# A change to a kernel

A Trainium2 kernel in raw Bass. Each change is traced through the code before it is run; then its result is given, and at the end why.

## The inputs

From the reference program:

~~~python
D_MODEL = 1024
BATCH = 1
SEQ = 512
DEPTH = 2
DEC_BATCH = 1
DEC_SEQ = 32
PAST_LEN = 512
CHUNK = 64
N_RET_HEADS = 4
RET_DK = 128
RET_DV = 256
RET_ROPE_THETA = 10000.0
N_DIFF_HEADS = 8
DIFF_HD = 64
DIFF_ROT = DIFF_HD // 4
ROPE_THETA = 500000.0
Q_BLOCK = 128
D_FF = 2816
CONV_W = 3
EPS = 1e-6
RET_QK = N_RET_HEADS * RET_DK
RET_V = N_RET_HEADS * RET_DV
DIFF_W = N_DIFF_HEADS * 2 * DIFF_HD
SPLITS = (RET_QK, RET_QK, RET_V, RET_V, DIFF_W, DIFF_W, DIFF_W, D_MODEL, D_MODEL)
IN_W = sum(SPLITS)
kernel_name = 'hybrid_retention_diffattn_streaming_step'
_drawn_inputs = setup_inputs
def setup_inputs(seed: int = 0) -> dict:
    key = jax.random.key(seed)
    ks = jax.random.split(key, 24)
    def nrm(k, shape, scale):
        return jax.random.normal(k, shape, jnp.float32) * scale
    return {
        'x_prompt': nrm(ks[0], (BATCH, SEQ, D_MODEL), 1.0),
        'x_sample': nrm(ks[1], (DEC_BATCH, DEC_SEQ, D_MODEL), 1.0),
        'cache_k': nrm(ks[2], (DEPTH, DEC_BATCH, PAST_LEN, N_DIFF_HEADS, 2 * DIFF_HD), 1.0),
        'cache_v': nrm(ks[3], (DEPTH, DEC_BATCH, PAST_LEN, N_DIFF_HEADS, 2 * DIFF_HD), 1.0),
        'state_ret': nrm(ks[4], (DEPTH, DEC_BATCH, N_RET_HEADS, RET_DK, RET_DV), 0.5),
        'state_conv': nrm(ks[5], (DEPTH, DEC_BATCH, CONV_W - 1, 2 * D_FF), 1.0),
        'norm1_g': 1.0 + nrm(ks[6], (DEPTH, D_MODEL), 0.05),
        'w_in': nrm(ks[7], (DEPTH, D_MODEL, IN_W), D_MODEL ** -0.5),
        'ret_norm_g': 1.0 + nrm(ks[8], (DEPTH, RET_DV), 0.05),
        'q_norm_g': 1.0 + nrm(ks[9], (DEPTH, DIFF_HD), 0.05),
        'k_norm_g': 1.0 + nrm(ks[10], (DEPTH, DIFF_HD), 0.05),
        'lambda_q1': nrm(ks[11], (DEPTH, DIFF_HD), 0.1),
        'lambda_k1': nrm(ks[12], (DEPTH, DIFF_HD), 0.1),
        'lambda_q2': nrm(ks[13], (DEPTH, DIFF_HD), 0.1),
        'lambda_k2': nrm(ks[14], (DEPTH, DIFF_HD), 0.1),
        'diff_norm_g': 1.0 + nrm(ks[15], (DEPTH, 2 * DIFF_HD), 0.05),
        'w_branch_a': nrm(ks[16], (DEPTH, RET_V, D_MODEL), RET_V ** -0.5),
        'w_branch_b': nrm(ks[17], (DEPTH, DIFF_W, D_MODEL), DIFF_W ** -0.5),
        'w_out': nrm(ks[18], (DEPTH, D_MODEL, D_MODEL), D_MODEL ** -0.5),
        'norm2_g': 1.0 + nrm(ks[19], (DEPTH, D_MODEL), 0.05),
        'w_up': nrm(ks[20], (DEPTH, D_MODEL, 2 * D_FF), D_MODEL ** -0.5),
        'conv_w': nrm(ks[21], (DEPTH, CONV_W, 2 * D_FF), CONV_W ** -0.5),
        'conv_b': nrm(ks[22], (DEPTH, 2 * D_FF), 0.02),
        'w_down': nrm(ks[23], (DEPTH, D_FF, D_MODEL), D_FF ** -0.5),
    }
def setup_inputs(seed=0):
    import zlib
    import numpy as np
    out = dict(_drawn_inputs(seed))
    spreads = {}
    factors = {'conv_b': 2.787}
    for name, (base, spread) in spreads.items():
        noise = np.random.default_rng([zlib.crc32(name.encode()), seed]).standard_normal(out[name].shape)
        drawn = base * np.exp(spread * noise) if base else spread * noise
        out[name] = __import__('jax').numpy.asarray(drawn.astype(out[name].dtype))
    for name, factor in factors.items():
        out[name] = (out[name] * factor).astype(out[name].dtype)
    return out
~~~

## The kernel

This version passes the check below. Parts that the changes do not touch are left out, as marked.

~~~python
from contextlib import ExitStack
import numpy as np
import concourse.bass as bass
from concourse import mybir
F32 = mybir.dt.float32
F32R = mybir.dt.float32r
ALU = mybir.AluOpType
ACT = mybir.ActivationFunctionType
AX = mybir.AxisListType.X
ds = bass.ds
P = 128
DEPTH = 2
# ... lines 13 to 17 left out
HALF = TOK // 2
NT = SEQ // P
TILES = NT + 1
ROWS = [P] * NT + [DEC]
RET_HEADS, RET_DK, RET_DV = 4, 128, 256
DIFF_HEADS, DIFF_HD, DIFF_ROT = 8, 64, 16
HW = 2 * DIFF_HD
# ... lines 25 to 28 left out
UC = 256
# ... lines 30 to 37 left out
ORDER = [("S", 1), ("D", 4), ("R", 1), ("M", 1), ("F", 1), ("G", 1)]
# ... lines 39 to 67 left out
class Counts:
# ... lines 69 to 79 left out
    def layer(self, sem):
        return sum(self.per.get(name, {}).get(sem, 0) * times for name, times in ORDER)
class Stream:
# ... lines 83 to 111 left out
    def at(self, sem, key=None, k=None):
        if k is None:
            k = self.known.keys[(self.phase, sem, key)] if self.known else 1
        k = max(k, self.waited.get(sem, k))
        self.waited[sem] = k
        if self.known is None:
            return self.handles(sem), 1
        c = self.known
        if self.phase == "P":
            return self.handles(sem), k
        value = c.per.get("P", {}).get(sem, 0) + k
        if self.phase == "end":
            return self.handles(sem), value + DEPTH * c.layer(sem)
        value += c.start(self.phase).get(sem, 0)
        if c.layer(sem):
            value = self.layer * c.layer(sem) + value
        each = c.per.get(self.phase, {}).get(sem, 0)
        if self.index is not None and each:
            value = self.index * each + value
        return self.handles(sem), value
    def own(self):
        sem, k = self.last or (self.step, self.here.get(self.step, 0))
        return self.at(sem, k=k)
    def up(self, sem, key=None, n=1):
        self.here[sem] = self.here.get(sem, 0) + n
        if key is not None and self.first():
            assert (self.phase, sem, key) not in self.seen.keys, (self.phase, sem, key)
            self.seen.keys[(self.phase, sem, key)] = self.here[sem]
        if n == 1:
            self.last = (sem, self.here[sem])
        return self.handles(sem), n
    def note(self, sem, key):
        if self.first():
            self.seen.keys[(self.phase, sem, key)] = self.here[sem]
    def prime(self, sem, n):
        self.e.sem_inc(self.handles(sem), n)
        self.here[sem] = self.here.get(sem, 0) + n
def program(nc, A, known):
# ... lines 150 to 152 left out
    with ctx:
        def sem(name):
# ... lines 155 to 178 left out
        at = 0
# ... lines 180 to 192 left out
        par = sb("par", [P, DEPTH, NVEC + 12 * FT + 2 * DIFF_HD])
# ... lines 194 to 202 left out
        ss = sb("ss", [P, 60])
        ms = sb("ms", [P, 60])
# ... lines 205 to 213 left out
        rawq = sb("rawq", [P, TILES, UC], F32, base)
        rk = rawq
        with ExitStack() as s:
# ... lines 217 to 230 left out
            sums = sb("sums", [P, 2, 2], F32, s)
# ... lines 232 to 250 left out
            up = sb("up", [P, 2, 2, GP + 2], F32, s)
# ... lines 252 to 257 left out
        BANK = dict(mm0=0, mm1=512, s0=1024, s0b=1536, s1=2048, s1b=2560, t=3072, o=3584)
        UP_BANKS = (("s0", "s1", "s0b", "s1b"), ("mm0", "mm1", "t", "o"))
        M_BANKS = ("mm0", "mm1", "t", "o")
        D_BANKS = dict(k=("mm0", "mm1", "o", "mm0", "t"), v=("mm1", "mm0", "mm1", "mm0", "o"))
        TILE_ORDER = (NT,) + tuple(range(NT))
        S_BANKS = ("o", "s0", "s1", "s0b", "s1b")
        def down_bank(n):
            return ("mm0", "mm1", "t")[(n + 2) % 3]
        def pv(bank, rows, n, off=0):
            return ps[0:rows, BANK[bank] + off:BANK[bank] + off + n]
        UNITS = dict(S=1, D=4, R=11, M=16, F=FB + KC, G=FB + KC)
        FIRST = dict(S=0, D=1, R=17, M=28, F=44, G=55)
        LEN = dict(S=[UNIT], D=[UNIT] * 4, R=[UNIT] * 11, M=[UNIT] * 16, F=[UNIT] * FB + [DU] * KC, G=[UNIT] * FB + [DU] * KC)
        def units(phase, l, i):
            def wide(k):
                return UNIT, A["w_units"][ds(l, 1), ds(k, 1), :, :].rearrange("a b p n -> p (a b n)")
            if phase == "D":
# ... lines 275 to 282 left out
        def slot(phase, j):
            return (j + (phase in ("D", "R", "G"))) % 2
# ... lines 285 to 293 left out
        def kv_store(S, e, l, i, name, buf):
            dst = A[f"new_{name}_prompt"][ds(l, 1), 0, :, ds(i * 2, 2), :].rearrange("a (c p) h d -> p (a c) h d", p=P)
            e.dma_start(dst, buf[:, 0:NT, :].rearrange("p c (h d) -> p c h d", h=2)).then_inc(*S.up("kv_out", (name, 0), n=16))
            dst = A[f"new_{name}_sample"][ds(l, 1), 0, :, ds(i * 2, 2), :].rearrange("a s h d -> s a h d")
            e.dma_start(dst, buf[0:DEC, NT:TILES, :].rearrange("p c (h d) -> p c h d", h=2)).then_inc(
                *S.up("kv_out", (name, 4), n=16))
        def sync_program(S):
            e = S.e
            def load_unit(phase, j, what):
                e.wait_ge(*S.at("w_ready", k=2 * j - 4))
                if phase == "D" and j == 1:
                    e.wait_ge(*S.at("mm_ready", k=-NT if S.index else 0))
                if phase == "D" and j > 1:
# ... lines 307 to 322 left out
            e.dma_start(prob[:, :, 0:4 * DIFF_HD], A["lambdas"]).then_inc(*S.up("lambdas", "in", n=16))
            for l in S.layers():
                for phase, _ in ORDER:
                    for i in S.bodies(phase):
# ... lines 327 to 332 left out
                        if phase == "D":
# ... lines 334 to 372 left out
            e.wait_ge(*S.at("st_out0", k=0))
            e.wait_ge(*S.at("st_out1", k=0))
            e.wait_ge(*S.at("cs_out", k=0))
            e.wait_ge(*S.at("w_ready", k=0))
        def pool_program(S):
            e = S.e
            def lo(phase, j, parts=(0, 1)):
                n = prep_len(phase, j)
                s = slot(phase, j)
                for part in parts:
                    a, b = part * n // 2, (part + 1) * n // 2
                    e.wait_ge(*S.at("hi_ready", ("hi", j, part) if phase == "P" else None, None if phase == "P" else 2 * j - 1 + part))
                    e.tensor_tensor(wlo[:, s, a:b], raw[:, s, a:b], whi[:, s, a:b].bitcast(F32), ALU.subtract).then_inc(
                        *S.up("w_ready", ("lo", j, part)))
            def power(n, key, at=0):
                e.wait_ge(*S.at("dve_step", ("ms", key)))
                e.tensor_tensor(rstd[:, at:at + n], ms[:, at:at + n], mhalf[:, at:at + n], ALU.pow).then_inc(
                    *S.up("pool_step", ("rstd", key)))
            def norm_power(bank):
                e.wait_ge(*S.at(f"dve_free_{bank}", "mean"))
                e.tensor_tensor(rs1[:, :], ms5[:, :], mhalf[:, 0:TILES], ALU.pow).then_inc(*S.up("rs_ready", "rstd"))
            S.prime("w_ready", 4)
            S.prime("pool_step", 1)
            e.memset(mhalf[:, :], -0.5).then_inc(*S.up("pool_step"))
            e.memset(one[:, :], 1.0).then_inc(*S.up("pool_step", "one"))
            lo("P", 0)
# ... lines 399 to 405 stand in the diff
                    e.memset(rawk[:, NT, :], 0.0).then_inc(*S.up("pool_step"))
                    e.memset(odif[:, NT, :], 0.0).then_inc(*S.up("pool_step"))
                    e.memset(nmax[:, :, :], 0.0).then_inc(*S.up("pool_step"))
# ... lines 409 to 416 stand in the diff
                    lo("D", 3)
                    lo("D", 4)
                for _ in S.bodies("R"):
                    for j in range(1, UNITS["R"] + 1):
                        lo("R", j)
                        if j % 3 == 2:
                            h = j // 3
                            e.wait_ge(*S.at("dve_step", ("ms", "ret", h)))
                            e.tensor_tensor(rsr[:, :], msr[:, :], mhalf[:, 0:TILES], ALU.pow).then_inc(*S.up("pool_step", ("rstd", "ret", h)))
                for _ in S.bodies("M"):
                    lo("M", 1)
                    lo("M", 2)
                    power(20, "dif0", 0)
                    power(20, "dif1", 20)
                    for j in range(3, 17):
                        lo("M", j)
                for _ in S.bodies("F"):
                    lo("F", 1)
                    norm_power("t")
                    for j in range(2, UNITS["F"] + 1):
                        lo("F", j)
                for _ in S.bodies("G"):
                    for j in range(1, UNITS["G"] + 1):
                        lo("G", j)
        def pe_program(S):
# ... lines 442 to 469 left out
            def t_tile(j, col, half, X, act=0, dve=0, bank=None, chunk=None, last=None, first=False):
# ... lines 471 to 474 left out
                for c in range(KC):
                    w0 = c * UC + col * P
                    hi, lo = (X[:, c, v, half * HALF:(half + 1) * HALF] for v in (0, 1))
# ... lines 478 to 483 left out
                    e.matmul(out, wh, lo, start=False, stop=False)
# ... lines 485 to 487 left out
            def stats(bank):
                acquire(bank, dve=2)
                e.wait_ge(*S.at("acc_ready", k=0))
                blocks = [(m, m * P, (m + 1) * P) for m in range(NT)] + [(NT, SEQ - DEC, TOK), (NT, SEQ, TOK)]
                for m, a, b in blocks:
                    ins = e.matmul(pv(bank, b - a, 1, m), acc[:, a:b], one[:, :], start=True, stop=True)
                ins.then_inc(*S.up("st_ready", "stats"))
# ... lines 495 to 511 left out
            def n_tile(j, m, X, act=0, dve=0, chunk=None, bank=None):
                bank = bank or mm_bank()
                acquire(bank, act, dve)
                if m < NT:
                    out = pv(bank, P, UC)
                    for c in range(KC):
                        hi, lo = (X[:, c, v, m * P:(m + 1) * P] for v in (0, 1))
# ... lines 519 to 525 left out
                        ins = e.matmul(out, lo, wh, start=False, stop=(c == KC - 1))
# ... lines 527 to 551 left out
            for _ in S.layers():
                for _ in S.bodies("S"):
                    start()
                    for c in range(KC):
                        weights(0, c)
                        for m in range(NT):
                            if m in (0, 2):
                                half_ready(c, m // 2)
                            out = pv(S_BANKS[m], P, UC)
                            hi, lo = (hl1[:, c, v, m * P:(m + 1) * P] for v in (0, 1))
                            wh, wl = (w[:, 0, c * UC:(c + 1) * UC] for w in (whi, wlo))
                            e.matmul(out, hi, wh, start=(c == 0), stop=False)
                            e.matmul(out, hi, wl, start=False, stop=False)
# ... lines 565 to 573 stand in the diff
                    n_unit(0, hl1, banks=D_BANKS["k"])
                    def cached_keys(hh):
                        e.wait_ge(*S.at(f"cache_k{hh}", "in"))
                        acquire("t", act=1)
                        for c in range(NT):
# ... lines 579 to 585 stand in the diff
                                feature_transposes(lambda m: rawq[0:ROWS[m], m, hh * P:(hh + 1) * P], f"s{hh}", ("q", hh), 1, 0)
                    n_unit(1, hl1, after=queries, banks=D_BANKS["v"])
                    cached_keys(0)
                    filled = [0, None]
                    def fill(n):
                        for kind, t, c in FILL[filled[0]:filled[0] + n]:
                            u = 2 if kind == "g" else 3
                            if kind == "s":
                                raw_here(u)
                            elif t == 0:
                                weights(u, c)
                            if c == 0 or kind == "s":
                                filled[1] = mm_bank()
                                acquire(filled[1], act=1, dve=int(kind == "s"))
                            bank, s = filled[1], slot("D", u)
                            if kind == "g":
                                out = pv(bank, P, HALF)
                                w0 = c * UC + (t // 2) * P
                                hi, lo = (hl1[:, c, v, (t % 2) * HALF:(t % 2 + 1) * HALF] for v in (0, 1))
                                wh, wl = whi[:, s, w0:w0 + P], wlo[:, s, w0:w0 + P]
                                e.matmul(out, wh, hi, start=(c == 0), stop=False)
                                e.matmul(out, wh, lo, start=False, stop=False)
                                ins = e.matmul(out, wl, hi, start=False, stop=(c == KC - 1))
                                keys = [("T", 2, t // 2, t % 2)] + ([("end", 2)] if t == 3 else [])
                            elif kind == "q":
                                out = pv(bank, P, UC)
                                hi, lo = (hl1[:, c, v, t * P:(t + 1) * P] for v in (0, 1))
# ... lines 613 to 615 left out
                                ins = e.matmul(out, lo, wh, start=False, stop=(c == KC - 1))
# ... lines 617 to 629 left out
                    def scores(n):
                        hh, ib = steps[n]
                        bank = f"s{n % 2}"
                        if ib < NT:
# ... lines 634 to 640 left out
                            for c in range(2):
                                rows = slice(c * DIFF_HD, (c + 1) * DIFF_HD)
# ... lines 643 to 764 left out
                for _ in S.bodies("M"):
# ... lines 766 to 779 left out
                    def ret_ready(c, half):
                        if c == 0:
                            e.wait_ge(*S.at("dve_free_s1", ("lo", "ret", KC - 3)))
                        if c == KC - 2:
                            e.wait_ge(*S.at("dve_free_s0", ("lo", "ret", KC - 2)))
                        if c == KC - 1:
                            e.wait_ge(*S.at("dve_free_s1", ("lo", "ret", KC - 1)))
# ... lines 787 to 793 left out
                    def dif_ready(c, half):
                        if c == 0:
                            e.wait_ge(*S.at("dve_free_s1", ("lo", "dif", KC - 3)))
                        if c == KC - 2:
                            e.wait_ge(*S.at("dve_free_s0", ("lo", "dif", KC - 2)))
                        if c == KC - 1:
                            e.wait_ge(*S.at("dve_free_s1", ("lo", "dif", KC - 1)))
                    for u in range(4):
                        t_unit(8 + u, hl1, dve=1, chunk=dif_ready if u == 0 else None)
                    def merged(c, half):
                        if c == 0:
                            e.wait_ge(*S.at("dve_step", ("lo", "mer", 10, 3)))
                        if c >= KC - 2:
                            e.wait_ge(*S.at("dve_step", ("lo", "mer", 11, 2 * (c - KC + 2) + half)))
                    for u in range(4):
                        t_unit(12 + u, hl2, dve=1, chunk=merged if u == 0 else None)
                def feed_forward(phase):
                    start()
                    for j in range(FB):
                        for t in range(4):
                            t_tile(j, 1 - t // 2, t % 2, hl1, dve=1 + t % 2, bank=UP_BANKS[j % 2][t], last=(t == 3), first=(t == 0),
                                   chunk=half_ready if phase == "F" and j == 0 and t < 2 else None)
                            if phase == "F" and j == 0 and t == 0:
                                stats("t")
                            if phase == "F" and j == 0 and t == 2:
                                spread("mm0", "mm1")
# ... lines 820 to 825 left out
                    def down(u, half, k0, k1):
                        n = 2 * u + half
                        s = slot(phase, FB + u)
                        a, width = half * HALF, HALF + 2 * half
                        out = pv(down_bank(n), P, width)
                        if k0 == 0:
                            acquire(down_bank(n), dve=1 + half)
                        for k in range(k0, k1):
# ... lines 834 to 836 left out
                            hi, lo = (act[:, k, v, a:a + width] for v in (0, 1))
                            e.matmul(out, wh, hi, start=(k == 0), stop=False)
                            e.matmul(out, wh, lo, start=False, stop=False)
# ... lines 840 to 872 left out
        def act_program(S):
# ... lines 874 to 935 left out
            for l in S.layers():
                for _ in S.bodies("S"):
# ... lines 938 to 940 left out
                    for m in range(NT):
                        e.wait_ge(*S.at("mm_ready", ("N", 0, m)))
                        e.activation(rawq[:, m, :], pv(S_BANKS[m], P, UC), ACT.Copy, scale=rs1[:, m:m + 1]).then_inc(
# ... lines 944 to 947 left out
                for p in S.bodies("D"):
                    def square(buf, name):
                        e.wait_ge(*S.own())
                        e.activation(prob[:, :, :].rearrange("p a b -> p (a b)")[:, 0:TILES * UC],
                                     buf[:, :, :].rearrange("p a b -> p (a b)"), ACT.Square).then_inc(
                                         *S.up("act_step", key=("sq", name)))
                    for s in ("dve_step", "dve_free_o", "kv_out", "o_ready", "t_ready", "dve_free_mm1", "dve_free_s1b",
                              "act_free_mm0", "act_free_mm1", "act_free_t", "act_free_o", "act_free_s0", "act_free_s1"):
                        e.wait_ge(*S.at(s, k=0))
                    square(rawq, "q")
                    prev = None
                    for u, (name, buf) in enumerate((("k", rawk), ("v", vd))):
                        if u == 1:
                            e.wait_ge(*S.at("dve_free_t", ("rest", "k")))
                            e.wait_ge(*S.at("dve_step", ("ss", "q")))
                            square(rawk, "k")
                            hi("D", 2, 0)
                            hi("D", 2, 1)
                        for m in TILE_ORDER:
                            bank = D_BANKS[name][m]
                            if m == 0 and u == 0:
                                hi("D", 1, 0)
                                hi("D", 1, 1)
                            if m < NT:
                                e.wait_ge(*S.at("mm_ready", ("N", u, m)))
                                e.activation(buf[:, m, :], pv(bank, P, UC), ACT.Copy, scale=rs1[:, m:m + 1]).then_inc(
                                    *S.up(f"act_free_{bank}", (name, m)))
# ... lines 975 to 981 stand in the diff
                                    e.activation(qdT[:, hh, :], pv(f"s{hh}", P, TOK), ACT.Copy,
                                                 scale=DIFF_HD ** -0.5).then_inc(*S.up(f"act_free_s{hh}", ("q", hh)))
                                for c in range(2):
                                    rows = slice(c * DIFF_HD, (c + 1) * DIFF_HD)
                                    e.wait_ge(*S.own())
                                    e.activation(qs[rows, :, c * DEC:(c + 1) * DEC], qdT[rows, :, SEQ:TOK], ACT.Copy).then_inc(
                                        *S.up("act_step", key=("qs", c)))
                    e.wait_ge(*S.at("t_ready", ("kc", 0)))
                    e.activation(kcT[:, :], pv("t", P, PAST), ACT.Copy).then_inc(*S.up("act_free_t", ("kc", 0)))
                    cache_load(S, e, l, p, 1, "k")
                    def take_filled(n):
                        for kind, tt in filled_at(n):
                            if (kind, tt) == ("g", 1):
                                hi("D", 3, 0)
                                hi("D", 3, 1)
                            if kind == "g":
# ... lines 998 to 1002 left out
                                if tt == 3:
                                    hi("D", 4, 0)
                                    hi("D", 4, 1)
                            elif kind == "q":
# ... lines 1007 to 1010 left out
                                e.activation(rawq[:, tt, :], pv(bank, P, UC), ACT.Copy, scale=rs1[:, tt:tt + 1]).then_inc(
                                    *S.up(f"act_free_{bank}", ("q'", tt)))
                            else:
                                rest_copy("mm1", ("N", 3, NT), prev)
                    steps = [(hh, ib) for hh in range(2) for ib in range(TILES)]
                    def exps(n):
# ... lines 1017 to 1022 left out
                        if ib < NT:
                            k = (ib + 1) * P
                            for c in range(2):
                                src = pv(f"s{b}", P, k, c * 512)
                                dst = prob[:, b, c * 512:c * 512 + k]
                                i = e.activation(dst, src, ACT.Exp, bias=nmax[:, b, c:c + 1], accum_out=sums[:, b, c:c + 1])
# ... lines 1029 to 1032 left out
                        else:
                            e.activation(prob[0:2 * DEC, b, 0:TOK], pv(f"s{b}", 2 * DEC, TOK), ACT.Exp,
                                            bias=nmax[0:2 * DEC, b, 0:1], accum_out=sums[0:2 * DEC, b, 0:1]).then_inc(
# ... lines 1036 to 1086 left out
                for _ in S.bodies("R"):
# ... lines 1088 to 1098 left out
                    for hh in range(RET_HEADS):
                        for u, buf in ((0, rk), (1, vr), (2, gs)):
                            if hh == 0 and u == 0:
                                continue
                            for m in TILE_ORDER:
# ... lines 1104 to 1118 left out
                                if m < NT:
# ... lines 1120 to 1124 left out
                                    else:
                                        e.activation(buf[:, m, :], pv(bank, P, UC), ACT.Copy, scale=rs1[:, m:m + 1]).then_inc(
# ... lines 1127 to 1315 left out
                            norm_square(c, part)
                for _ in S.bodies("F"):
                    feed_forward("F")
                for _ in S.bodies("G"):
                    feed_forward("G")
        def squares(S, e, hh, ib):
            r = ROWS[ib]
            bank = "to"[ib % 2]
            key = ("o", hh, ib) if ib < NT else ("os", hh)
            e.wait_ge(*S.at(f"dve_free_{bank}", key))
            e.wait_ge(*S.own())
            e.activation(acc[0:r, 0:RET_DV], pv(bank, r, RET_DV), ACT.Square, accum_out=ssr[0:r, ib, hh:hh + 1]).then_inc(
                *S.up(f"act_free_{bank}", key))
        def dve_program(S):
            e = S.e
            def mean(n, width, key, at=0, sums=None):
                e.wait_ge(*S.own())
                e.tensor_scalar(ms[:, at:at + n], ss[:, at:at + n] if sums is None else sums, 1.0 / width, EPS, ALU.mult, ALU.add).then_inc(
                    *S.up("dve_step", key=("ms", key)))
            def norm_mean(bank):
                e.wait_ge(*S.at("st_ready", "stats"))
                e.wait_ge(*S.own())
                e.tensor_scalar(ms5[:, 0:NT], pv(bank, P, NT), 1.0 / D_MODEL, EPS, ALU.mult, ALU.add).then_inc(
                    *S.up(f"dve_free_{bank}"))
                e.tensor_scalar(ms5[0:2 * DEC, NT:TILES], pv(bank, 2 * DEC, 1, NT), 1.0 / D_MODEL, EPS, ALU.mult, ALU.add).then_inc(
                    *S.up(f"dve_free_{bank}", "mean"))
            def spread_copy(bank, scale):
                e.wait_ge(*S.at("s_ready", "spread"))
                e.wait_ge(*S.own())
                e.tensor_scalar(spread_rstd[:, :], pv(bank, P, TOK), scale, None, ALU.mult).then_inc(
                    *S.up(f"dve_free_{bank}", "spread"))
            def norm_lo(c, part, g):
                h = span(part)
                e.wait_ge(*S.at("h_hi", ("hi", c, part)))
                e.wait_ge(*S.own())
                e.scalar_tensor_tensor(out=hl1[:, c, 1, h], in0=x[:, c, h], scalar=g, in1=hl1[:, c, 0, h].bitcast(F32),
                                       op0=ALU.mult, op1=ALU.subtract).then_inc(*S.up("h_lo", ("lo", c, part)))
            def norm_sum(c, part):
                e.wait_ge(*S.at("sq_ready", ("sq", c, part)))
                e.wait_ge(*S.own())
                e.tensor_tensor(acc[:, :], acc[:, :], sq[:, c % 2, :], ALU.add).then_inc(*S.up("acc_ready", ("acc", c)))
            def normed_samples():
                e.wait_ge(*S.own())
                e.tensor_tensor(xs[:, :, :], hl1[:, :, 0, SEQ:TOK].bitcast(F32), hl1[:, :, 1, SEQ:TOK].bitcast(F32), ALU.add).then_inc(
                    *S.up("xs_ready", "xs"))
            def norm_behind(n, g, sums):
                if n == 2 * KC - 1:
                    norm_lo(KC - 1, 1, g(KC - 1))
                    if sums:
                        norm_sum(KC - 1, 1)
                elif n >= 2 and n % 2 == 0:
                    norm_lo(n // 2 - 1, None, g(n // 2 - 1))
                    if n > 2 and sums:
# ... lines 1369 to 1374 left out
            e.memset(ss[:, :], 1.0).then_inc(*S.up("dve_step"))
# ... lines 1376 to 1385 left out
            for l in range(DEPTH):
                v = prob[:, l, 0:4 * DIFF_HD].rearrange("p (a b) -> p a b", a=4)
                e.wait_ge(*S.own())
                e.tensor_tensor(v[:, 0:2, :], v[:, 0:2, :], v[:, 2:4, :], ALU.mult).then_inc(*S.up("dve_step"))
                e.wait_ge(*S.own())
                e.tensor_reduce(lam_sum[:, 2 * l:2 * l + 2], v[:, 0:2, :], AX, ALU.add).then_inc(*S.up("lam_ready"))
            for l in S.layers():
                def sample_sum(buf, bank, key, *name):
                    e.wait_ge(*S.at(f"act_free_{bank}", ("rest",) + key))
                    for g in (2, 3):
                        e.wait_ge(*S.own())
                        e.scalar_tensor_tensor(out=rest[:, :], in0=ps[g * DEC:(g + 1) * DEC, BANK[bank]:BANK[bank] + UC],
                                               scalar=rs1[0:DEC, NT:TILES], in1=rest[:, :], op0=ALU.mult, op1=ALU.add).then_inc(
                                                   *S.up("dve_step"))
                    e.wait_ge(*S.own())
                    e.scalar_tensor_tensor(out=buf, in0=pv(bank, DEC, UC), scalar=rs1[0:DEC, NT:TILES], in1=rest[:, 0:UC],
                                           op0=ALU.mult, op1=ALU.add).then_inc(*S.up(f"dve_free_{bank}", ("rest",) + name))
                def layer_lambda(l):
                    e.wait_ge(*S.at("tables", k=0))
                    e.wait_ge(*S.at("params", k=0))
                    e.wait_ge(*S.at("act_step", "lexp"))
                    e.wait_ge(*S.own())
                    e.tensor_tensor(lam[:, l:l + 1], lam_exp[:, 2 * l + 1:2 * l + 2], lam_exp[:, 2 * l:2 * l + 1], ALU.subtract).then_inc(
                        *S.up("dve_step"))
                    e.wait_ge(*S.own())
                    e.tensor_tensor(lam[:, l:l + 1], lam[:, l:l + 1], lamc[:, l:l + 1], ALU.subtract).then_inc(*S.up("dve_step"))
                    e.wait_ge(*S.own())
                    e.memset(sgn[0:DEC, l:l + 1], 1.0).then_inc(*S.up("dve_step"))
                    e.wait_ge(*S.own())
                    e.tensor_copy(sgn[DEC:2 * DEC, l:l + 1], lam[0:DEC, l:l + 1]).then_inc(*S.up("dve_step"))
# ... lines 1416 to 1422 stand in the diff
                    e.tensor_scalar(hr[:, :], rs1[:, :], 0.5, None, ALU.mult).then_inc(*S.up("dve_step"))
                    layer_lambda(l)
                for p in S.bodies("D"):
                    lreg = l
                    e.wait_ge(*S.at("pool_step", k=0))
                    def qk_sums(name):
                        e.wait_ge(*S.at("act_step", ("sq", name)))
                        e.wait_ge(*S.own())
# ... lines 1431 to 1437 stand in the diff
                        e.tensor_tensor(b3, b3, rstd[:, 0:20].unsqueeze(2).broadcast_to([P, 20, DIFF_HD]), ALU.mult).then_inc(
                            *S.up("dve_step"))
# ... lines 1440 to 1445 stand in the diff
                        t1, t2 = (rt[:, k, :].rearrange("p (m h d) -> p m h d", m=TILES, h=4) for k in (0, 1))
                        e.wait_ge(*S.own())
                        e.tensor_tensor(t1, x2, s, ALU.mult).then_inc(*S.up("dve_step"))
                        e.wait_ge(*S.own())
                        e.tensor_tensor(t2, x1, s, ALU.mult).then_inc(*S.up("dve_step"))
                        e.wait_ge(*S.own())
                        e.tensor_tensor(x1, x1, c, ALU.mult).then_inc(*S.up("dve_step"))
                        e.wait_ge(*S.own())
                        e.tensor_tensor(x2, x2, c, ALU.mult).then_inc(*S.up("dve_step"))
                        e.wait_ge(*S.own())
                        e.tensor_tensor(x1, x1, t1, ALU.subtract).then_inc(*S.up("dve_step"))
                        e.wait_ge(*S.own())
# ... lines 1458 to 1465 stand in the diff
                    def maxes(n):
                        hh, ib = steps[n]
                        b = n % 2
                        e.wait_ge(*S.at("s_ready", ("s", n)))
                        if n >= 2:
                            e.wait_ge(*S.at("act_free_s%d" % b, ("exp", n - 2)))
                        if ib < NT:
                            k = (ib + 1) * P
                            v = pv(f"s{b}", P, 1024).rearrange("p (c n) -> p c n", c=2)
                            e.wait_ge(*S.own())
                            e.memset(v[0:CHUNK, :, k - CHUNK:k], NEG).then_inc(*S.up("dve_step"))
                            e.wait_ge(*S.own())
                            e.tensor_reduce(nmax[:, b, :], v[:, :, 0:k], AX, ALU.max, negate=True).then_inc(
                                *S.up("dve_step", key=("max", n)))
                        else:
                            e.wait_ge(*S.own())
                            e.tensor_reduce(nmax[0:2 * DEC, b, 0:1], pv(f"s{b}", 2 * DEC, TOK), AX, ALU.max, negate=True).then_inc(
                                *S.up("dve_step", key=("max", n)))
                    def combine(n):
# ... lines 1485 to 1490 left out
                        if ib < NT:
                            k = (ib + 1) * P
                            e.reciprocal(rinv[:, n % 4, 0:2], sums[:, b, :]).then_inc(*S.up("dve_step"))
                            e.wait_ge(*S.own())
                            e.scalar_tensor_tensor(out=rinv[:, n % 4, 2:3], in0=sums[:, b, 0:1], scalar=lam[:, ds(lreg, 1)], in1=rinv[:, n % 4, 1:2], op0=ALU.mult, op1=ALU.mult).then_inc(
                                *S.up("dve_step"))
                            e.wait_ge(*S.own())
                            e.scalar_tensor_tensor(out=prob[:, b, 0:k], in0=prob[:, b, 512:512 + k], scalar=rinv[:, n % 4, 2:3], in1=prob[:, b, 0:k], op0=ALU.mult, op1=ALU.add).then_inc(
                                *S.up("dve_step", key=("a", n)))
                        else:
                            r = 2 * DEC
                            e.reciprocal(rinv[0:r, n % 4, 0:1], sums[0:r, b, 0:1]).then_inc(*S.up("dve_step"))
# ... lines 1503 to 1510 left out
                    def weights_of_sample(n):
# ... lines 1512 to 1518 left out
                        e.tensor_tensor(aTs[:, 0:NT, :], v[:, 0:NT, 0:DEC], aTt[:, 0:NT, :], ALU.add).then_inc(
                            *S.up("dve_free_t"))
                        e.wait_ge(*S.own())
                        e.tensor_tensor(aTs[0:DEC, NT, :], v[0:DEC, NT, 0:DEC], aTt[0:DEC, NT, :], ALU.add).then_inc(
# ... lines 1523 to 1525 left out
                    for n in range(10):
# ... lines 1527 to 1530 left out
                        if ("s", 0) in filled_at(n - 1):
                            e.wait_ge(*S.at("s_ready", ("q", 1)))
                            sample_sum(rawq[0:DEC, NT, :], "mm1", ("N", 3, 4), "q'")
                for _ in S.bodies("R"):
                    for hh in range(RET_HEADS):
# ... lines 1536 to 1552 left out
                        e.tensor_tensor(t1, x2, s, ALU.mult).then_inc(*S.up("dve_step"))
                        e.wait_ge(*S.own())
                        e.tensor_tensor(t2, x1, s, ALU.mult).then_inc(*S.up("dve_step"))
                        e.wait_ge(*S.own())
                        e.tensor_tensor(x1, x1, c, ALU.mult).then_inc(*S.up("dve_step"))
                        e.wait_ge(*S.own())
                        e.tensor_tensor(x2, x2, c, ALU.mult).then_inc(*S.up("dve_step"))
                        e.wait_ge(*S.own())
                        e.tensor_tensor(x1, x1, t1, ALU.subtract).then_inc(*S.up("dve_step"))
                        e.wait_ge(*S.own())
                        e.tensor_tensor(x2, x2, t2, ALU.add).then_inc(*S.up("dve_step", key=("rope", hh)))
# ... lines 1564 to 1571 left out
                        def gate(m):
# ... lines 1573 to 1575 left out
                            e.scalar_tensor_tensor(out=gs[:, m, :], in0=gs[:, m, :], scalar=1.0,
                                                   in1=pv(bank, P, UC), op0=ALU.add, op1=ALU.mult).then_inc(
# ... lines 1578 to 1598 left out
                        for g in (2, 3):
                            e.wait_ge(*S.own())
                            e.tensor_tensor(rest[:, :], ps[g * DEC:(g + 1) * DEC, BANK[bank]:BANK[bank] + UC], rest[:, :], ALU.add).then_inc(
                                *S.up("dve_step"))
                        e.wait_ge(*S.own())
                        e.tensor_tensor(rest[:, 0:UC], pv(bank, DEC, UC), rest[:, 0:UC], ALU.add).then_inc(
# ... lines 1605 to 1623 left out
                        e.scalar_tensor_tensor(out=gs[0:DEC, NT, :], in0=gs[0:DEC, NT, :], scalar=1.0,
                                               in1=rest[:, 0:UC], op0=ALU.add, op1=ALU.mult).then_inc(
# ... lines 1626 to 1631 left out
                        e.scalar_tensor_tensor(out=sout[:, 1, :], in0=sin[:, :], scalar=g32[:, head:head + 1],
                                               in1=pv("s1", P, RET_DV), op0=ALU.mult, op1=ALU.add).then_inc(
# ... lines 1634 to 1638 left out
                        e.tensor_scalar(msr[:, :], ssr[:, :, head], 1.0 / RET_DV, EPS,
                                        ALU.mult, ALU.add).then_inc(*S.up("dve_step", key=("ms", "ret", hh)))
                        e.wait_ge(*S.at("pool_step", ("rstd", "ret", hh)))
                        e.tensor_tensor(rsr[:, :], rsr[:, :], rs1[:, :], ALU.mult).then_inc(*S.up("dve_step", key=("rsr", hh)))
                for _ in S.bodies("M"):
                    e.wait_ge(*S.at("act_free_o", k=0))
                    e.wait_ge(*S.at("act_free_t", k=0))
                    def sums_of_dif(q):
                        e.wait_ge(*S.at("act_step", ("sqd", q)))
                        e.wait_ge(*S.own())
                        e.tensor_reduce(ss[:, q * 20:q * 20 + 20], squares_of_dif[:, :, :].rearrange("p m (h d) -> p (m h) d", h=4), AX, ALU.add).then_inc(
                            *S.up("dve_step", key=("ssd", q)))
                        mean(20, HW, f"dif{q}", q * 20)
# ... lines 1652 to 1671 left out
                    def ret_lo(c):
# ... lines 1673 to 1675 left out
                        e.scalar_tensor_tensor(out=hl2[:, c, 1, :], in0=pv(f"s{c % 2}", P, TOK), scalar=g, in1=hl2[:, c, 0, :].bitcast(F32),
                                               op0=ALU.mult, op1=ALU.subtract).then_inc(
                                                   *S.up(f"dve_free_s{c % 2}", ("lo", "ret", c)))
# ... lines 1679 to 1703 left out
                    for u in range(4):
                        j = 4 + u
                        for t in range(4):
                            bank = M_BANKS[t]
                            c, h0 = 2 * u + t // 2, (t % 2) * HALF
                            if t % 2:
                                e.wait_ge(*S.at(f"act_free_s{c % 2}", ("dif", c)))
                                e.wait_ge(*S.own())
                                e.scalar_tensor_tensor(out=hl1[:, c, 1, :], in0=pv(f"s{c % 2}", P, TOK), scalar=gd[:, ds(l, 1)],
                                                       in1=hl1[:, c, 0, :].bitcast(F32), op0=ALU.mult, op1=ALU.subtract).then_inc(
                                    *S.up(f"dve_free_s{c % 2}", ("lo", "dif", c)))
# ... lines 1715 to 1718 left out
                            e.scalar_tensor_tensor(out=mer[:, c, h0:h0 + HALF], in0=mer[:, c, h0:h0 + HALF], scalar=1.0,
                                                   in1=pv(bank, P, HALF), op0=ALU.add, op1=ALU.mult).then_inc(
# ... lines 1721 to 1723 left out
                    for u in range(4):
                        j = 8 + u
                        for t in range(4):
# ... lines 1727 to 1731 left out
                            e.scalar_tensor_tensor(out=tb[:, c, h0:h0 + HALF], in0=tb[:, c, h0:h0 + HALF], scalar=1.0,
                                                   in1=pv(bank, P, HALF), op0=ALU.add, op1=ALU.mult).then_inc(
                                *S.up(f"dve_free_{bank}"))
                            e.wait_ge(*S.own())
                            e.scalar_tensor_tensor(out=mer[:, c, h0:h0 + HALF], in0=mer[:, c, h0:h0 + HALF], scalar=0.5,
                                                   in1=tb[:, c, h0:h0 + HALF], op0=ALU.mult, op1=ALU.add).then_inc(
# ... lines 1738 to 1740 left out
                            e.scalar_tensor_tensor(out=hl2[:, c, 1, h0:h0 + HALF], in0=mer[:, c, h0:h0 + HALF], scalar=0.5, in1=hl2[:, c, 0, h0:h0 + HALF].bitcast(F32), op0=ALU.mult, op1=ALU.subtract).then_inc(
                                *S.up("dve_step", key=("lo", "mer", j, t)))
                    for n in range(2 * KC):
# ... lines 1744 to 1747 left out
                        e.tensor_tensor(v, v, pv(M_BANKS[t], P, HALF), ALU.add).then_inc(*S.up(f"dve_free_{M_BANKS[t]}", ("x", u, t)))
                        norm_behind(n, lambda c: column(l, NORM2 + c), True)
                def feed_forward(phase):
# ... lines 1751 to 1766 left out
                    def taps(j, s):
                        e.wait_ge(*S.at("act_step", ("tap0", j, s)))
                        for v in (1, 2):
                            e.wait_ge(*S.own())
                            e.scalar_tensor_tensor(out=ca[:, s, :], in0=up[:, j % 2, s, v:v + GP], scalar=w(2 + v, j, s), in1=ca[:, s, :],
                                                   op0=ALU.mult, op1=ALU.add).then_inc(
                                *S.up("dve_step", key=("taps", j, s) if v == 2 else None))
                    def gated(j):
                        e.wait_ge(*S.at("act_step", ("th", j)))
                        e.wait_ge(*S.own())
                        e.scalar_tensor_tensor(out=th[:, :], in0=th[:, :], scalar=1.0, in1=ca[:, 1, :],
                                               op0=ALU.add, op1=ALU.mult).then_inc(*S.up("dve_step"))
# ... lines 1779 to 1795 left out
                    if phase == "F":
                        norm_mean("t")
# ... lines 1798 to 1815 left out
                    for n in range(2 * KC):
# ... lines 1817 to 1819 left out
                        if n % 2 == 0:
                            v = x[:, c, 0:HALF]
                            e.tensor_tensor(v, v, pv(bank, P, HALF), ALU.add).then_inc(*S.up(f"dve_free_{bank}", ("x", n)))
                        else:
                            v = x[:, c, HALF:SEQ]
                            e.tensor_tensor(v, v, pv(bank, P, SEQ - HALF), ALU.add).then_inc(*S.up(f"dve_free_{bank}"))
                            v = x[:, c, SEQ:TOK]
                            e.tensor_tensor(v, v, pv(bank, P, DEC, SEQ + 2 - HALF), ALU.add).then_inc(*S.up(f"dve_free_{bank}", ("x", n)))
# ... lines 1828 to 1845 left out
        with nc.Block() as block:
            @block.sync
            def _(e):
                sync_program(Stream(e, "sync", known, seen, sem))
            @block.gpsimd
            def _(e):
                pool_program(Stream(e, "pool", known, seen, sem))
            @block.tensor
            def _(e):
                pe_program(Stream(e, "pe", known, seen, sem))
            @block.scalar
            def _(e):
                act_program(Stream(e, "act", known, seen, sem))
            @block.vector
            def _(e):
                dve_program(Stream(e, "dve", known, seen, sem))
# ... lines 1862 to 1926 left out
~~~

## The check

Each version is built for the chip and then run in the instruction-level simulator with its race detector on. The run must end, and the outputs must be finite and agree with the reference within bounds. A version can fail by a data race, a semaphore race, a deadlock, NaN or inf, wrong values, a read of memory that it has not written, or a refusal by the build. The simulator fills memory that was never written with NaN and refuses most reads of bytes that still belong to an earlier tile.

## Change 1, to the kernel above

~~~diff
--- before.py
+++ after.py
@@ -399,7 +399,7 @@
             for l in S.layers():
                 for _ in S.bodies("S"):
                     lo("S", 1)
-                    norm_power("t")
+                    norm_power("mm1")
                     for s in ("act_step", "dve_step", "cs_out"):
                         e.wait_ge(*S.at(s, k=0))
                     e.memset(rawq[:, NT, :], 0.0).then_inc(*S.up("pool_step", "zeroed"))
@@ -409,8 +409,12 @@
                     e.wait_ge(*S.own())
                     e.memset(qs[:, :, :], 0.0).then_inc(*S.up("pool_step"))
                 for p in S.bodies("D"):
-                    power(20, "q")
-                    lo("D", 1)
+                    if p == 0:
+                        lo("D", 1)
+                        power(20, "q")
+                    else:
+                        power(20, "q")
+                        lo("D", 1)
                     lo("D", 2, (0,))
                     power(20, "k")
                     lo("D", 2, (1,))
@@ -565,9 +569,9 @@
                             ins = e.matmul(out, lo, wh, start=False, stop=(c == KC - 1))
                             if c == KC - 1:
                                 ready(ins, ("N", 0, m))
-                    stats("t")
                     e.wait_ge(*S.at("xs_ready", k=0))
                     ready(sample_products(S_BANKS[NT], 0), ("N", 0, NT), ("end", 0))
+                    stats("mm1")
                 for p in S.bodies("D"):
                     start()
                     tile[0] = 1
@@ -579,7 +583,7 @@
                             ins = e.transpose(pv("t", P, P, c * P), kc_n[:, c, :], ident)
                         ins.then_inc(*S.up("t_ready", ("kc", hh)))
                     def queries(m):
-                        if m == 1:
+                        if m == (2 if p == 0 else 1):
                             e.wait_ge(*S.at("tables", k=0))
                             e.wait_ge(*S.at("dve_step", ("rope", "q")))
                             for hh in range(2):
@@ -975,7 +979,7 @@
                             else:
                                 rest_copy(bank, ("N", u, m), prev)
                                 prev = (f"dve_free_{bank}", ("rest", name))
-                            if u == 1 and m == 2:
+                            if u == 1 and m == (3 if p == 0 else 2):
                                 e.wait_ge(*S.at("pool_step", k=0))
                                 for hh in range(2):
                                     e.wait_ge(*S.at("s_ready", ("q", hh)))
@@ -1416,7 +1420,7 @@
                     e.wait_ge(*S.own())
                     e.tensor_tensor(gd[:, l:l + 1], vecs[:, l, 18:19], lamc[:, 2 + l:3 + l], ALU.mult).then_inc(*S.up("dve_step"))
                 for _ in S.bodies("S"):
-                    norm_mean("t")
+                    norm_mean("mm1")
                     e.wait_ge(*S.at("pool_step", "zeroed"))
                     sample_sum(rawq[0:DEC, NT, :], S_BANKS[NT], ("N", 0, NT), "q")
                     e.wait_ge(*S.at("rs_ready", "rstd"))
@@ -1431,7 +1435,7 @@
                         e.tensor_reduce(ss[:, 0:20], prob[:, :, :].rearrange("p a b -> p (a b)")[:, 0:TILES * UC].rearrange(
                             "p (g d) -> p g d", d=DIFF_HD), AX, ALU.add).then_inc(*S.up("dve_step", key=("ss", name)))
                         mean(20, DIFF_HD, name)
-                    def qk_apply(buf, name, v):
+                    def qk_apply(buf, name, v, between=None):
                         e.wait_ge(*S.at("pool_step", ("rstd", name)))
                         b3 = buf[:, :, :].rearrange("p m (h d) -> p (m h) d", d=DIFF_HD)
                         e.wait_ge(*S.own())
@@ -1440,6 +1444,8 @@
                         e.wait_ge(*S.own())
                         e.tensor_tensor(b3, b3, qkg[:, ds(lreg, 1), v, :].broadcast_to([P, 20, DIFF_HD]), ALU.mult).then_inc(
                             *S.up("dve_step"))
+                        if between:
+                            between()
                         b4 = buf[:, :, :].rearrange("p m (h d) -> p m h d", d=DIFF_HD)
                         x1, x2 = b4[:, :, :, 0:8], b4[:, :, :, 8:16]
                         c, s = (t.unsqueeze(2).broadcast_to([P, TILES, 4, 8]) for t in (dcos, dsin))
@@ -1458,8 +1464,11 @@
                         e.tensor_tensor(x2, x2, t2, ALU.add).then_inc(*S.up("dve_step", key=("rope", name)))
                     qk_sums("q")
                     sample_sum(rawk[0:DEC, NT, :], "t", ("N", 0, 4), "k")
-                    qk_apply(rawq, "q", 0)
-                    qk_sums("k")
+                    if p == 0:
+                        qk_apply(rawq, "q", 0, between=lambda: qk_sums("k"))
+                    else:
+                        qk_apply(rawq, "q", 0)
+                        qk_sums("k")
                     qk_apply(rawk, "k", 1)
                     sample_sum(vd[0:DEC, NT, :], "o", ("N", 1, 4), "v")
                     steps = [(hh, ib) for hh in range(2) for ib in range(TILES)]
~~~

### Trace

1. Hunks in order.
 - Pool S: `norm_power("mm1")` waits on `dve_free_mm1` in place of `dve_free_t`.
 - Pool D: for `p == 0`, `lo("D", 1)` (`w_ready`) precedes `power(20, "q")` (`pool_step`). Other bodies keep the old order.
 - PE S: `stats` goes to bank mm1 and moves behind the sample products.
 - PE D: `queries` fires at m == 2 for p == 0, otherwise at m == 1.
 - Act D: the `qdT` and `qs` copies come at m == 3 for p == 0, otherwise at m == 2.
 - DVE S: `norm_mean("mm1")`.
 - DVE D: `qk_apply` gains `between`. For p == 0, `qk_sums("k")` runs between the gain multiply and the rotation. For the others it runs after the rotation. Touched: `ss`, `ms`, `prob`, `dve_step`.

2. S phase, bank mm1. `stats` calls `acquire(bank, dve=2)`. `norm_mean` makes exactly two increments of `dve_free_mm1`, the second keyed "mean". `norm_power` waits `S.at("dve_free_mm1", "mean")`, the same name. The bank name agrees in all three programs. S_BANKS are o, s0, s1, s0b and s1b, so mm1 is not a product bank and no accumulation group is open in it. The body of `acquire` is left out, but the two declared frees match the two made. Mm1 at offset 512 fp32 is a whole 2 KiB bank of its own.

3. S phase, order. Could the later `stats` close a cycle? It now follows the wait `S.at("xs_ready", k=0)` and `sample_products`. DVE runs `norm_mean` first and waits `st_ready`; `sample_sum` comes later and reads `rs1`. The products need `xs_ready`, counted with k=0, so from an earlier phase, and nothing from S's own `norm_mean`. PE therefore reaches `stats` without DVE. No cycle there. At the start of D, Act waits `dve_free_mm1` with k=0, so its entry is ordered behind both reads of the bank.

4. D phase, body 0, DVE `dve_step` counts from the body's start (printed increments):
 - `qk_sums("q")`: ss q = 1, ms q = 2.
 - `sample_sum(rawk ...)`: two steps for g = 2 and 3, giving 3 and 4.
 - `qk_apply` q: rstd multiply = 5, gain multiply = 6.
 - `between`: ss k = 7, ms k = 8.
 - rotation: t1 = 9, t2 = 10, x1·c = 11, x2·c = 12, subtract = 13, rope q = 14.
 Lines around `sample_sum` are shown in full enough for this. A constant extra would shift both orders alike.

5. Is body 0 free of a cycle? ss k needs ("sq", "k") from Act. Act does `square(rawk, "k")` at u == 1 after `dve_free_t` ("rest","k") and ss q, both earlier on DVE. PE at m == 2 of unit 1 waits for rope q. It must first have acquired banks o, mm1, mm0 and mm1 for m = 4, 0, 1 and 2. Act frees mm1 with ("v", 0) after `square` k, with no need of rope q. Act waits `s_ready` ("q", hh) only at m == 3, after copying m = 2; PE issues the queries after tile 2. The m = 3 tile has its own bank mm0, freed at ("v", 1). This runs.

6. Body 0, buffers. Does `mean` k overwrite `ms[:, 0:20]` while Pool reads it for q? DVE waited `pool_step` ("rstd", "q") before the multiply at 5, so that read has completed. Does Pool's power k overwrite `rstd[:, 0:20]` under the q multiply? It waits ms k = 8, past 5. Both are ordered. Moving `lo("D", 1)` forward needs only `hi_ready` from Act's u == 0, m == 0 place, which does not need rstd q. `w_ready` and `pool_step` are different semaphores, so their internal counts do not move.

7. Bodies 1 to 3. How do their waits find a key's count? `up` records `seen.keys[(self.phase, sem, key)] = self.here[sem]` only `if ... self.first()`, with an assertion that the key is new. `at` uses `self.known.keys[(self.phase, sem, key)]` and adds `self.index * each`. The key holds no body index. All four D bodies therefore share the positions recorded in the first, and this is valid only if every body increments each semaphore in one order.

8. Is that order equal? For p = 1 the DVE order is: ss q 1, ms q 2, sums 3 and 4, multiplies 5 and 6, t1 7, t2 8, x1·c 9, x2·c 10, subtract 11, rope q 12, ss k 13, ms k 14. Totals agree, so `each` is right, but the positions do not. The table says ms k = 8 and rope q = 14.

9. Effect on Pool at p = 1. `power(20, "k")` waits `S.at("dve_step", ("ms", "k"))`, which is base + `each` + 8. That is met when the t2 multiply of the q rotation completes. Then Pool runs `e.tensor_tensor(rstd[:, 0:20], ms[:, 0:20], ...)`. DVE writes `ms[:, 0:20]` for k only at step 14. Does another wait restore the order? Before power k, Pool does `lo("D", 2, (0,))`, waiting `hi_ready` from Act. Act's `hi("D", 2, 0)` follows `square(rawk, "k")`, which waits ss q and `dve_free_t`, both before DVE's mean k. DVE's mean k itself waits only for its own step. Nothing connects mean k's completion to Pool's read, nor Pool's read to mean k's write. The `waited` maximum does not help, since Pool's printed D waits on `dve_step` reach only ms q = 2 and the same 8.

10. Consequence by value. If Pool is early it raises q's mean to the power -0.5 again, and DVE applies q's rstd to k, since ("rstd", "k") is posted anyway. If Pool is late the numbers are right. The access pair is unordered either way.

11. The rope q wait at p = 1 asks for 14 in place of 12, so PE also waits for ss k and ms k. These need Act's square k, which precedes the u == 1 tiles and needs no query. It is a longer wait, not a cycle. The Act and PE moves concern `s_ready`, `act_free_s0`, `act_free_s1` and `act_step` entries, and the v copies increment `act_free_mm0`, `act_free_mm1` and `act_free_o`. Orders within each printed semaphore do not change between bodies.

12. Could `p` be a register, making `p == 0` meaningless? `S.bodies` is left out. The passing `k=-NT if S.index else 0` branches in Python on the body index, and the recording in the first body with an assertion fits unrolled bodies. If the loop were traced once, the change would act differently; this is the remaining doubt.

13. Weighing. The S change and body 0 hold. In bodies 1 to 3 the key ("ms", "k") taken from body 0 releases Pool six steps early, leaving its read of `ms[:, 0:20]` unordered with DVE's write. The race detector should meet this on any schedule, before wrong k norms are compared at the end. The increments all come from one in-order engine with exact totals, so a semaphore race is less likely. Forecast: a data race on `ms` in the second D body.

Verdict before the run: it fails with a data race (chance of passing: 6 in 100).

### Result

The version failed with a data race.

~~~text
RaceCondition: Single-core race (core 0)
WRITE(ms) without proper synchronization with prior op READ(ms) which is Pool instruction #32, but this WRITE is only synchronized with Pool instructions through #28.
Prior Instruction I-757 :  PL TensorTensor wait:S[dve_step]>=96 out=[dt.float32@rstd_set:[[60, 128], [1, 20]]] in=[dt.float32@ms_set:[[60, 128], [1, 20]], dt.float32@mhalf_set:[[60, 128], [1, 20]]] op=AluOpType.pow  update:S[pool_step]++1
Current Instruction I-25105 : DVE TensorScalarPtr wait:S[dve_step]>=101 out=[dt.float32@ms_set:[[60, 128], [1, 20]]] in=[dt.float32@ss_set:[[60, 128], [1, 20]], 0.015625, 0.000001] op0=AluOpType.mult reverse0=False op1=AluOpType.add reverse1=False apply_transpose=False is_tensor_scalar_addr=False is_scalar_tensor_tensor=False is_tensor_tensor_scan=False negate_second_output=False  update:S[dve_step]++1
~~~

## Trying a fix

Step 9 of the trace found it: 96 is 88 + 8, Pool's `power(20, "k")`; 101 is 88 + 13, the wait of DVE's `mean` for k. The write ends at 88 + 14, the position recorded for ("rope", "q"), so later bodies need that wait on Pool.

~~~diff
--- before.py
+++ after.py
@@ -417,4 +417,6 @@
                         lo("D", 1)
                     lo("D", 2, (0,))
+                    if p > 0:
+                        e.wait_ge(*S.at("dve_step", ("rope", "q")))
                     power(20, "k")
                     lo("D", 2, (1,))
~~~

In later bodies Pool now waits for 88 + 14 = 102, where `mean` has written k, so read and write of `ms` are ordered. `waited` likely keeps 14 for the wait inside `power`. Body 0 keeps its early power. No increment changes and DVE reaches step 14 without k's rstd, so no cycle is added. The remaining risk is a later fault of the moved S bank or the queries. Chance of passing: 86 in 100.

The patched version passed the check.

The run confirms that the added Pool wait orders the read of `ms` behind k's mean; the patched version was not run on a chip. It cures the fault, and the whole change stays. The wait is right only because rope q's recorded 14 happens to be ms k's place in later bodies. PE's `queries` still wait there for 14, though rope q is step 12; that order is longer than needed, but safe.

## Why change 1 failed

`S.up` stores a key's count only in the first D body, and `S.at` reuses it with `self.index * each`. The rule is in the code: a recorded count names a key's increment in a later body only if that increment stands at the same position there. In the kernel before the change every body ran `qk_sums("k")` after the rotation, and that protected Pool's read.

A chip would be exposed too: engines synchronise only through semaphores, as the Trainium skill's architecture page says, so Pool could raise q's mean and k would get q's factor (not run).

The trace in hindsight. Steps 7 to 9 decided it. Step 7 is too strict where it calls shared positions valid only if every body increments each semaphore in one order: the patched version keeps both orders of `dve_step` and passes. What counts is that each wait's recorded count, or an earlier wait of the same engine, directly or through another engine's waits, covers the increment it needs in that body, and that a count higher than needed closes no cycle. Steps 8 and 9 hold. Step 12's doubt about `p` is settled: the failing instruction follows the `else` order, so `p == 0` does select per body. Step 2 rested on the unseen body of `acquire`, and step 5 on the unseen `n_unit` for when `queries` runs. That the failing body is the second is likely, since the message names no body. The patched version keeps the S-phase move to mm1 and the later queries, so the simulator raised nothing against them. It also keeps the longer wait of step 11, which bore out as no cycle.

To carry over. When a change reorders instructions in only some repetitions of a body whose waits reuse counts recorded in the first repetition, recount every keyed increment per semaphore in both orders; equal totals do not protect the positions.
